# A change to a kernel

A Trainium2 kernel in Tile. Each change is traced through the code before it is run; then its result is given, and at the end why.

## The inputs

From the reference program:

~~~python
D_MODEL = 2048
BATCH = 1
SEQ = 512
DEPTH = 1
D_MIX = D_MODEL
D_SGU = D_MIX // 2
D_NA = D_MIX - D_SGU
SGU_CHUNK = 128
SGU_GROUP = 128
SGU_GROUPS = D_SGU // SGU_GROUP
NA_HEAD_DIM = 64
NA_HEADS = D_NA // NA_HEAD_DIM
GRID_W = 64
NA_KH_MAX = 8
NA_KW = 16
NA_QC = 16
NA_KC = NA_QC + NA_KW
IN_SPLITS = (D_SGU, 2 * D_SGU, 3 * D_SGU, 3 * D_SGU + D_NA, 3 * D_SGU + 2 * D_NA, 3 * D_SGU + 3 * D_NA)
D_IN = 3 * D_SGU + 4 * D_NA
DEEPNORM_ALPHA = (2 * DEPTH) ** 0.25
DEEPNORM_BETA = (8 * DEPTH) ** -0.25
ADA_SCALE = 0.1
LN_EPS = 1e-5
kernel_name = "hybrid_sgu_natten_deepnorm_adaln"
_first_inputs = setup_inputs
_narrow_inputs = setup_inputs
_drawn_inputs = setup_inputs
def setup_inputs(seed: int = 0) -> dict:
    key = jax.random.key(seed)
    ks = jax.random.split(key, 14)
    f32 = jnp.float32
    n = lambda k, s: jax.random.normal(k, s, f32)
    return {
        "x": n(ks[0], (BATCH, SEQ, D_MODEL)),
        "c": n(ks[1], (BATCH, D_MODEL)),
        "w_ada": n(ks[2], (DEPTH, D_MODEL, 3 * D_MODEL)) * (D_MODEL ** -0.5) * ADA_SCALE,
        "b_ada": n(ks[3], (DEPTH, 3 * D_MODEL)) * 0.01,
        "w_in": n(ks[4], (DEPTH, D_MODEL, D_IN)) * (D_MODEL ** -0.5),
        "sgu_norm_g": 1.0 + 0.02 * n(ks[5], (DEPTH, D_SGU)),
        "sgu_norm_b": 0.02 * n(ks[6], (DEPTH, D_SGU)),
        "w_spatial": n(ks[7], (DEPTH, SGU_GROUPS, SGU_CHUNK, SGU_CHUNK)) * (SGU_CHUNK ** -0.5),
        "b_spatial": 1.0 + 0.02 * n(ks[8], (DEPTH, SGU_GROUPS, SGU_CHUNK)),
        "rpb": 0.1 * n(ks[9], (DEPTH, NA_HEADS, 2 * NA_KH_MAX - 1, 2 * NA_KW - 1)),
        "w_out": n(ks[10], (DEPTH, D_MIX, D_MODEL)) * (D_MIX ** -0.5) * DEEPNORM_BETA,
        "ln_g": 1.0 + 0.02 * n(ks[11], (DEPTH, D_MODEL)),
        "ln_b": 0.02 * n(ks[12], (DEPTH, D_MODEL)),
    }
def setup_inputs(seed=0):
    import zlib
    import numpy as np
    out = dict(_first_inputs(seed))
    spreads = {}
    factors = {'b_ada': 8.0,
     'sgu_norm_g': 8.0,
     'sgu_norm_b': 8.0,
     'b_spatial': 8.0,
     'rpb': 8.0,
     'ln_g': 2.905,
     'ln_b': 2.906}
    for name, (base, spread) in spreads.items():
        noise = np.random.default_rng([zlib.crc32(name.encode()), seed]).standard_normal(out[name].shape)
        drawn = base * np.exp(spread * noise) if base else spread * noise
        out[name] = __import__('jax').numpy.asarray(drawn.astype(out[name].dtype))
    for name, factor in factors.items():
        out[name] = (out[name] * factor).astype(out[name].dtype)
    return out
def setup_inputs(seed=0):
    out = dict(_narrow_inputs(seed))
    wider = {'sgu_norm_g': 5.23,
     'sgu_norm_b': 5.03,
     'b_spatial': 5.85,
     'rpb': 4.42,
     'ln_g': 3.27,
     'ln_b': 3.27}
    for name, times in wider.items():
        mean = out[name].mean()
        out[name] = (mean + times * (out[name] - mean)).astype(out[name].dtype)
    return out
def setup_inputs(seed=0):
    import zlib
    import numpy as np
    out = dict(_drawn_inputs(seed))
    spreads = {}
    factors = {}
    for name, (base, spread) in spreads.items():
        noise = np.random.default_rng([zlib.crc32(name.encode()), seed]).standard_normal(out[name].shape)
        drawn = base * np.exp(spread * noise) if base else spread * noise
        out[name] = __import__('jax').numpy.asarray(drawn.astype(out[name].dtype))
    for name, factor in factors.items():
        out[name] = (out[name] * factor).astype(out[name].dtype)
    return out
~~~

## The kernel

This version passes the check below. Parts that the changes do not touch are left out, as marked.

~~~python
from contextlib import ExitStack
import concourse.bass as bass
import concourse.tile as tile
from concourse import mybir
from concourse.masks import make_identity
from concourse._compat import with_exitstack
F32 = mybir.dt.float32
F32R = mybir.dt.float32r
AF = mybir.ActivationFunctionType
ALU = mybir.AluOpType
AX = mybir.AxisListType
PSUM = bass.MemoryType.PSUM
P = 128
D = 2048
T = 512
NK = D // P
NT = T // P
ALPHA = 2.0 ** 0.25
EPS = 1e-5
DH = 64
RPB_LEN = 512
# ... lines 22 to 33 stand in the diff
QUERIES = [(0, 192), (64, 320), (192, 448), (320, 512)]
SLOTS = [0, 192, 448, 704, 896]
def run(main, side, pace=1, start=0):
    for i, _ in enumerate(main):
        if i >= start:
            for _ in range(int((i - start + 1) / pace) - int((i - start) / pace)):
                next(side, None)
    for _ in side:
        pass
@with_exitstack
def hybrid_kernel(ctx: ExitStack, tc: tile.TileContext, x, c, w_ada, b_ada_cols, b_gate, w_in,
                  sgu_g, sgu_b, w_sp, b_sp, rpb, band_mask, w_out, ln_g, ln_b, out):
    nc = tc.nc
    pin = tc.keep_in_program_order
    const = ctx.enter_context(tc.tile_pool(name="const", bufs=1))
# ... lines 49 to 55 stand in the diff
        pool = rings[ring][turn[0] % 5 == 0 if len(rings[ring]) > 1 else 0]
        return pool.tile([P, T], F32, name="ps" + ring, tag=ring)
    x_v = x.rearrange("(n p) d -> n p d", p=P)
    out_v = out.rearrange("(n p) d -> n p d", p=P)
    w_in_v = w_in.rearrange("(k p) n -> p k n", p=P)
    w_out_v = w_out.rearrange("(k p) n -> p k n", p=P)
    w_ada_v = w_ada.rearrange("(k p) n -> p k n", p=P)
    c_sb = const.tile([P, NK], F32, name="c_sb")
# ... lines 64 to 66 left out
    nc.vector.tensor_scalar(out=bada[:, 1, :], in0=bada[:, 1, :], scalar1=1.0, scalar2=None, op0=ALU.add)
    one = const.tile([P, 1], F32, name="one")
    nc.vector.memset(one, 1.0)
    mask = const.tile([P, 160], F32, name="mask")
    nc.scalar.dma_start(out=mask, in_=band_mask)
    nc.scalar.activation(out=c_sb, in_=c_sb, func=AF.Silu)
# ... lines 73 to 76 left out
    h_hi = const.tile([P, NK, T], F32R, name="h_hi")
    h_lo = const.tile([P, NK, T], F32R, name="h_lo")
    gate1 = const.tile([P, D], F32, name="gate1")
    def tok(t):
        return slice(t * P, (t + 1) * P)
    def rsqrt_var(var, n, rstd):
        t = wst.tile([P, n], F32, name="vareps", tag="vareps", bufs=2)
        nc.vector.tensor_scalar(out=t, in0=var, scalar1=EPS, scalar2=None, op0=ALU.add)
        nc.gpsimd.tensor_tensor(out=rstd, in0=t, in1=mhalf[:, :n], op=ALU.pow)
    plan = []
    loaded = []
    ready = []
# ... lines 89 to 95 stand in the diff
    def gate_part(step):
# ... lines 97 to 103 stand in the diff
                ada_before.pop(0)
            elif w_room and (not ada_before or ada_before[0] > at[0]):
                load_w()
            else:
                return
    def load_w():
        what = plan[at[0]]
# ... lines 111 to 117 stand in the diff
            raw = wst.tile([P, 1024], F32, name="raw", tag="raw", bufs=RAW)
            o = 0
# ... lines 120 to 133 stand in the diff
                                           op0=ALU.mult, op1=ALU.add)
            return
        _, k0, pieces, lo = what
        shape = [P, 1024]
        if len(plan) - 6 < at[1] <= len(plan) - 2:
# ... lines 139 to 154 stand in the diff
        col, o = i * P if chan_major else part.start, 0
        for w in widths:
            if col < w:
                break
            col, o = col - w, o + 2 * w
        cs = slice(o + kl * w + col, o + kl * w + (col + P if chan_major else part.stop))
        if chan_major:
            trip = ((hi[:, cs], h_hi[:, kk, :]), (hi[:, cs], h_lo[:, kk, :]), (lo[:, cs], h_hi[:, kk, :]))
        else:
            t_hi, t_lo = h_hi[:, kk, of(i)], h_lo[:, kk, of(i)]
            trip = ((t_hi, hi[:, cs]), (t_hi, lo[:, cs]), (t_lo, hi[:, cs]))
        for j, (a, b) in enumerate(trip):
            nc.tensor.matmul(ps, lhsT=a, rhs=b, start=first and j == 0, stop=last and j == 2)
    def mm_vz(ps, wl, i, kl, first, last):
        if i >= 2:
            mm3(ps, wl, i, kl, True, first, last)
            return
        hi, lo, k0, (w, _) = wl
        cs = slice(kl * w, (kl + 1) * w)
        for t in range(2):
            a_hi, a_lo = [h[:, k0 + kl, tok(2 * i + t)] for h in (h_hi, h_lo)]
            for j, (a, b) in enumerate(((a_hi, hi), (a_hi, lo), (a_lo, hi))):
                nc.tensor.matmul(ps[:, t * w:(t + 1) * w], lhsT=a, rhs=b[:, cs], start=first and t == 0 and j == 0,
                                 stop=last and t == 1 and j == 2)
    def project(kind, evac):
        pss = [bank("m") for _ in range(4)]
        for ch in range(8):
            wl = next_w()
            for i in range(4):
                for kl in range(2):
                    ends = ch + kl == 0, ch == 7 and kl == 1
                    if kind == "vz":
                        mm_vz(pss[i], wl, i, kl, *ends)
                    else:
                        mm3(pss[i], wl, i, kl, kind == "c", *ends)
# ... lines 190 to 203 stand in the diff
    for step in range(32):
        plan.insert(first_gate + (step // 2) * 5 + 3 * (step % 2), step)
    for col in (COL_V, COL_U, COL_ZA):
        plan_group(w_in_v, [(col + 512, 512)], EVEN, "dve")
    for cg in range(4):
        plan_group(w_out_v, [(cg * 512, 512)], [8, 10, 12, 14, 0, 2, 4, 6], "dve")
# ... lines 210 to 215 stand in the diff
        return spool.tile([P, 1024], dtype, name="s", tag=f"s{i}")
    def four(*rooms):
# ... lines 218 to 225 stand in the diff
        def load_ada(tiles):
            k0, nk, j0, step = ada_plan[ada_at[0]]
            ada_at[0] += 1
            w = nk * P
            wt = ph1.tile([P, step, 2, w], F32, name="wada", tag="ada", bufs=ADA)
            for s in range(2):
                nc.sync.dma_start(out=wt[:, :, s, :],
                                  in_=w_ada_v[:, j0:j0 + step, s * D + k0 * P:s * D + k0 * P + w])
# ... lines 234 to 250 stand in the diff
                    cj = c_sb[:, j:j + 1]
                    acc = part[j % 2]
                    if j < 2:
                        nc.vector.tensor_scalar(out=acc, in0=wt[:, j - j0], scalar1=cj, scalar2=None, op0=ALU.mult)
                    else:
# ... lines 256 to 280 stand in the diff
                for kk in range(k0, k0 + nk):
                    make_h(kk, k0 < 2)
                    yield
        prep = prepare()
        def advance(n):
            for _ in range(n):
                next(prep, None)
        mv = ph1.tile([P, NT, 2], F32, name="mv")
        rstd = ph1.tile([P, NT], F32, name="rstd")
        for n in range(NT):
            for i in range(0, D, 1024):
                nc.sync.dma_start(out=xt[:, n, i:i + 1024], in_=x_v[n][:, i:i + 1024])
        def first_norm(n):
            xn = xt[:, n, :]
            st = ph1.tile([P, 4, 6], F32, name="st", tag="st", bufs=2)
            for i in range(4):
                nc.vector.bn_stats(out=st[:, i, :], in_=xn[:, i * 512:(i + 1) * 512])
            nc.vector.bn_aggr(out=mv[:, n, :], in_=st)
            nc.gpsimd.tensor_scalar(out=mv[:, n, 0:1], in0=mv[:, n, 0:1], scalar1=-1.0, scalar2=0.0, op0=ALU.mult, op1=ALU.add)
            nc.gpsimd.tensor_scalar(out=rstd[:, n:n + 1], in0=mv[:, n, 1:2], scalar1=1.0, scalar2=EPS, op0=ALU.mult, op1=ALU.add)
            nc.gpsimd.tensor_tensor(out=rstd[:, n:n + 1], in0=rstd[:, n:n + 1], in1=mhalf[:, 0:1], op=ALU.pow)
            for q in range(4):
# ... lines 303 to 309 stand in the diff
                yield
        for n in range(NT - 1):
            for _ in first_norm(n):
                pass
# ... lines 314 to 378 stand in the diff
        hs = slice(half * 512, (half + 1) * 512)
        wsT, bs, sv = [t.rearrange("p (g q) -> p g q", g=4) for t in (wsT, bs, sv)]
        nc.scalar.dma_start(out=gB, in_=sgu_g[:, hs].to_broadcast([P, 512]))
        nc.scalar.dma_start(out=bB, in_=sgu_b[:, hs].to_broadcast([P, 512]))
        nc.scalar.dma_start(out=wsT, in_=w_sp[:, half * 4:(half + 1) * 4, :])
        nc.scalar.dma_start(out=bs, in_=b_sp[:, hs].rearrange("o (g p) -> o g p", g=4).to_broadcast([P, 4, P]))
        for n in range(4):
            mvs = wst.tile([P, 4, 2], F32, name="mvs", tag="mvs", bufs=2)
            rs = wst.tile([P, 4], F32, name="rss", tag="rss", bufs=2)
            st = wst.tile([P, 4, 6], F32, name="sts", tag="sts", bufs=2)
            for g in range(4):
                nc.vector.bn_stats(out=st[:, g, :], in_=v[n][:, tok(g)])
                nc.vector.bn_aggr(out=mvs[:, g, :], in_=st[:, g, :])
            rsqrt_var(mvs[:, :, 1], 4, rs)
            yield
            for g in range(4):
                nc.vector.tensor_scalar(out=v[n][:, tok(g)], in0=v[n][:, tok(g)], scalar1=mvs[:, g, 0:1],
                                        scalar2=rs[:, g:g + 1], op0=ALU.subtract, op1=ALU.mult)
            nc.gpsimd.tensor_tensor(out=v[n], in0=v[n], in1=gB, op=ALU.mult)
            nc.gpsimd.tensor_tensor(out=v[n], in0=v[n], in1=bB, op=ALU.add)
            yield
        yield
        for g in range(4):
            ps = bank()
            for n in range(4):
                nc.tensor.matmul(ps[:, tok(n)], lhsT=v[n][:, tok(g)], rhs=wsT[:, g, :], start=True, stop=True)
            nc.vector.tensor_tensor(out=sv, in0=ps.rearrange("p (n q) -> p n q", n=4),
                                    in1=bs[:, g:g + 1, :].to_broadcast([P, 4, P]), op=ALU.add)
# ... lines 407 to 416 stand in the diff
        def f(i, ps):
            pr = i % 2
            for hd in range(2):
                own, other = half[hd], half[1 - hd]
                if i < 2:
                    t = k2[:, 2 * pr + hd, :]
                    nc.scalar.copy(out=t[own], in_=ps[own])
                    nc.scalar.copy(out=t[other], in_=ps[own])
                    nc.vector.tensor_tensor(out=klo[own, 2 * pr + hd, :], in0=ps[own], in1=t[own].bitcast(F32), op=ALU.subtract)
                else:
                    t = q2[:, 2 * pr + hd, :]
                    nc.scalar.copy(out=t[own], in_=ps[own])
                    nc.vector.tensor_tensor(out=t[other], in0=ps[own], in1=t[own].bitcast(F32), op=ALU.subtract)
        return f
    def y_slot(qi, pr):
        return y_b[qi // 2][(qi % 2) * 2 + pr]
    def evac_vz(qi, vb):
        def f(i, ps):
            if i >= 2:
                nc.scalar.activation(out=y_slot(qi, i - 2), in_=ps, func=AF.Silu)
            else:
                nc.scalar.copy(out=vb[:, 2 * i:2 * i + 2, :], in_=ps.rearrange("p (t c) -> p t c", t=2))
        return f
    v_hi = att.tile([P, 4, 4, P], F32R, name="v_hi", bufs=1)
    v_lo = att.tile([P, 4, 4, 64], F32R, name="v_lo", bufs=1)
    nc.vector.memset(v_hi[:, :, :, 64:].bitcast(F32), 1.0)
    klo = att.tile([P, 4, T], F32R, name="klo", bufs=1)
    for hd in range(2):
        nc.gpsimd.memset(klo[64 - 64 * hd:128 - 64 * hd, hd::2, :].bitcast(F32), 0.0)
    def attention(qi, kq, vb):
        k2, klo, q2 = kq
        def scores(pr, hd, s, top):
            h = 2 * pr + hd
            tt = att.tile([P, 256], F32, name="tt", tag="tt")
            nc.scalar.dma_start(out=tt, in_=rpb[qi * 4 + h])
            bm = att.tile([P, 640], F32, name="bm", tag="bm", bufs=2)
            for o, j0, n in ((0, 64, 192), (192, 0, 256), (448, 0, 192)):
                bmv, ttv = [t.rearrange("p (j r) -> p j r", r=4) for t in (bm[:, o:o + n], tt[:, j0:j0 + n])]
                nc.gpsimd.tensor_tensor(out=bmv, in0=ttv, in1=mask[:, o // 4:(o + n) // 4].rearrange("p (j o) -> p j o", o=1)
                                        .to_broadcast([P, n // 4, 4]), op=ALU.add)
            yield
            for half in range(2):
                ps = bank()
                o = SLOTS[2 * half]
                for t in range(2 * half, 2 * half + 2):
                    po = ps[:, SLOTS[t] - o:SLOTS[t + 1] - o]
# ... lines 463 to 465 left out
                nc.vector.scalar_tensor_tensor(out=s[:, o:o + 448], in0=ps[:, :448], scalar=DH ** -0.5,
                                               in1=bm[:, 192 * half:192 * half + 448], op0=ALU.mult, op1=ALU.add)
# ... lines 468 to 470 left out
            nc.gpsimd.tensor_copy(out=ends(top), in_=ends(s))
            yield
        def ends(a):
            n = a.shape[-1] // 64
            return a.rearrange("p (i k) -> p i k", k=64)[:, 0:n:n - 1]
        def maxima(top, out):
            nc.vector.transpose(out, top)
            r = att.tile([P, 32], F32, name="r", tag="rr", bufs=1)
            nc.vector.tensor_reduce(out=r, in_=out.rearrange("p (b k) -> p b k", k=32), axis=AX.X, op=ALU.max)
            yield
            g = att.tile([32, 4, 32], F32, name="g", tag="g", bufs=1)
            for q in range(4):
                nc.vector.tensor_copy(out=g[:, q], in_=r[32 * q:32 * q + 32])
            m = att.tile([P, 32], F32, name="m", tag="m", bufs=1)
# ... lines 485 to 487 left out
            nc.scalar.copy(out=top.rearrange("p (b k) -> p b k", k=32), in_=m.rearrange("p (b o) -> p b o", o=1).to_broadcast([P, 32, 32]))
# ... lines 489 to 492 left out
        def shift(s, m):
            twice = s[:, 64:832].rearrange("p (i b k) -> p i b k", i=3, b=2)
            mid = m[:, 64:448].rearrange("p (i o k) -> p i o k", i=3, o=1).to_broadcast([P, 3, 2, P])
            nc.gpsimd.tensor_tensor(out=twice, in0=twice, in1=mid, op=ALU.subtract)
            nc.gpsimd.tensor_tensor(out=ends(s), in0=ends(s), in1=ends(m), op=ALU.subtract)
        def values(pr, hd, hi, lo, sums):
            h = 2 * pr + hd
            ps = bank()
            for t in range(4):
                q, sl = slice(*QUERIES[t]), slice(SLOTS[t], SLOTS[t + 1])
                nc.tensor.matmul(ps[:, q], lhsT=v_hi[:, t, h, :], rhs=hi[:, sl], start=t == 0, stop=False, skip_group_check=True)
                nc.tensor.matmul(ps[0:64, q], lhsT=v_lo[:, t, h, :], rhs=hi[:, sl], start=False, stop=False, skip_group_check=True)
                nc.tensor.matmul(ps[:, q], lhsT=v_hi[:, t, h, :], rhs=lo[:, sl], start=False, stop=t == 3, skip_group_check=True)
            nc.vector.transpose(sums, ps[64:128])
            return ps
        vv = vb.rearrange("p t (h c) -> p t h c", h=4)
        nc.scalar.copy(out=v_hi[:, :, :, 0:64], in_=vv)
        nc.vector.tensor_tensor(out=v_lo, in0=vv, in1=v_hi[:, :, :, 0:64].bitcast(F32), op=ALU.subtract)
        for pr in range(2):
            last = qi == 3 and pr == 1
            sc = [room(0), att.tile([P, 1024], F32, name="s", tag="vb", bufs=1) if last else room(1)]
            sc = [t[:, :SLOTS[4]] for t in sc]
            x = att.tile([P, 2, 2 * T], F32, name="x", tag="hi", bufs=1)
            for hd in range(2):
                yield from scores(pr, hd, sc[hd], x[:, 0, hd * T:(hd + 1) * T])
            yield from maxima(x[:, 0], x[:, 1])
            for hd in range(2):
                shift(sc[hd], x[:, 1, hd * T:(hd + 1) * T])
                yield
            prob = []
            hi = att.tile([P, 2, 2 * T], F32R, name="hi", tag="hi", bufs=1)
            for hd, sh in enumerate(sc):
                hih, loh = hi[:, hd, :SLOTS[4]], room((2, 0 if last else 3)[hd], F32R)[:, :SLOTS[4]]
                prob.append((hih, loh))
                nc.scalar.activation(out=sh, in_=sh, func=AF.Exp)
                yield
                nc.scalar.copy(out=hih, in_=sh)
                yield
                nc.gpsimd.tensor_tensor(out=loh, in0=sh, in1=hih.bitcast(F32), op=ALU.subtract)
# ... lines 532 to 534 left out
            w = att.tile([P, T], F32, name="w", tag="w", bufs=1)
            pss = []
            for hd in range(2):
                pss.append(values(pr, hd, *prob[hd], w[64 * hd:64 * hd + 64]))
                yield
            rec = att.tile([P, 16, 1], F32, name="rec", tag="r", bufs=1)
            nc.vector.reciprocal(out=rec, in_=w.rearrange("p (b k) -> p b k", k=32)[:, :, 0:1])
            wide = att.tile([P, T], F32, name="wide", tag="hi", bufs=1)
            nc.scalar.copy(out=wide.rearrange("p (b k) -> p b k", k=32), in_=rec.to_broadcast([P, 16, 32]))
            yield
            nc.vector.transpose(w, wide)
            for hd in range(2):
                wh = w[64 * hd:64 * hd + 64]
                nc.vector.tensor_tensor(out=wh, in0=pss[hd][0:64], in1=wh, op=ALU.mult)
            yield
            nc.gpsimd.tensor_tensor(out=y_slot(qi, pr), in0=w, in1=y_slot(qi, pr), op=ALU.mult)
            yield
    def kq_tile():
        return (att.tile([P, 4, T], F32R, name="k2", tag="k2", bufs=1), klo,
# ... lines 554 to 575 stand in the diff
        def both():
            yield from project("vz", evac_vz(qi, vb))
            yield from project("c", evac_kq(next_kq))
        next_kq = kq = kq_tile()
        run(both(), side, *PACES[qi - 1])
    def gate_sum(pool):
        ones = pool.tile([P, P], F32R, name="ones")
        nc.vector.memset(ones.bitcast(F32), 1.0)
        for i in range(4):
            part = gate1[:, i * T:(i + 1) * T]
            hi, lo = [pool.tile([P, T], F32R, name=f"g{n}", tag=f"g{n}", bufs=2) for n in ("hi", "lo")]
            nc.scalar.copy(out=hi, in_=part)
            nc.vector.tensor_tensor(out=lo, in0=part, in1=hi.bitcast(F32), op=ALU.subtract)
            yield
            pg = bank()
            nc.tensor.matmul(pg, lhsT=ones, rhs=hi, start=True, stop=False)
            nc.tensor.matmul(pg, lhsT=ones, rhs=lo, start=False, stop=True)
            nc.vector.tensor_scalar(out=part, in0=pg, scalar1=1.0, scalar2=None, op0=ALU.add)
            yield
    last_att = attention(3, kq, vb)
    v1, y_a1 = [], []
    def gelu_to(tiles, rooms):
        def f(i, ps):
            if i % 2 == 0:
                tiles.extend(four(rooms[i // 2]))
            nc.scalar.activation(out=tiles[i], in_=ps, func=AF.Gelu)
        return f
    def last_two():
        yield from project("t", gelu_to(v1, (1, 3)))
        yield from project("c", gelu_to(y_a1, (0, 2)))
    run(last_two(), last_att, *PACES[3])
    att_ctx.close()
    with tc.tile_pool(name="sg1", bufs=1) as sg:
        gtiles = [sg.tile([P, 512], F32, name=f"sgp{i}") for i in range(5)]
        def gate_and_sgu():
            yield from sgu(1, v1, y_a1, *gtiles)
            yield from gate_sum(sg)
        def evac_za(i, ps):
            zt = sg.tile([P, T], F32, name="zt", tag="zt", bufs=2)
            nc.scalar.activation(out=zt, in_=ps, func=AF.Silu)
            nc.vector.tensor_tensor(out=y_a1[i], in0=y_a1[i], in1=zt, op=ALU.mult)
        run(project("c", evac_za), gate_and_sgu(), *PACE_GATE)
        for i, y in enumerate(y_b[0] + y_b[1] + y_a0 + y_a1):
            hi, lo = h_hi[:, i, :], h_lo[:, i, :]
            nc.scalar.copy(out=hi, in_=y)
            nc.vector.tensor_tensor(out=lo, in0=y, in1=hi.bitcast(F32), op=ALU.subtract)
    mid.close()
    with tc.tile_pool(name="ph3", bufs=1) as ph3:
        xr = ph3.tile([P, NT, D], F32, name="xr")
        for n in range(NT):
# ... lines 626 to 630 left out
        st = ph3.tile([P, NT, 5, 6], F32, name="st3")
        mv = ph3.tile([P, NT, 2], F32, name="mv3")
        rs = ph3.tile([P, NT], F32, name="rs3")
        hold[0] = ph3
        def evac_o(t, c0, ps, n):
            cs = slice(c0, c0 + ps.shape[-1])
            tmp = ph3.tile([P, T], F32, name="tmpo", tag="tmpo", bufs=2)[:, :ps.shape[-1]]
            nc.vector.tensor_tensor(out=tmp, in0=ps, in1=gate1[:, cs], op=ALU.mult)
            nc.vector.scalar_tensor_tensor(out=xr[:, t, cs], in0=xr[:, t, cs], scalar=ALPHA, in1=tmp, op0=ALU.mult, op1=ALU.add)
            nc.vector.bn_stats(out=st[:, t, n, :], in_=xr[:, t, cs])
        def finish(t):
            nc.vector.bn_aggr(out=mv[:, t, :], in_=st[:, t, :5 if t == NT - 1 else 4])
            rsqrt_var(mv[:, t, 1:2], 1, rs[:, t:t + 1])
            nb = ph3.tile([P, 1], F32, name="nb", tag="nb", bufs=2)
            nc.vector.scalar_tensor_tensor(out=nb, in0=mv[:, t, 0:1], scalar=-1.0, in1=rs[:, t:t + 1], op0=ALU.mult, op1=ALU.mult)
            half = SPLIT[t] // 2
            cs = slice(2 * half, D)
            nc.scalar.activation(out=xr[:, t, cs], in_=xr[:, t, cs], func=AF.Identity, scale=rs[:, t:t + 1], bias=nb)
            nc.gpsimd.tensor_tensor(out=xr[:, t, cs], in0=xr[:, t, cs], in1=gl[:, cs], op=ALU.mult)
            nc.gpsimd.tensor_tensor(out=xr[:, t, cs], in0=xr[:, t, cs], in1=bl[:, cs], op=ALU.add)
            for i in range(2):
                ds = slice(i * half, (i + 1) * half)
                nc.vector.scalar_tensor_tensor(out=xr[:, t, ds], in0=xr[:, t, ds], scalar=mv[:, t, 0:1], in1=gl[:, ds],
                                               op0=ALU.subtract, op1=ALU.mult)
                nc.vector.scalar_tensor_tensor(out=xr[:, t, ds], in0=xr[:, t, ds], scalar=rs[:, t:t + 1], in1=bl[:, ds],
                                               op0=ALU.mult, op1=ALU.add)
                nc.sync.dma_start(out=out_v[t][:, ds], in_=xr[:, t, ds])
            nc.sync.dma_start(out=out_v[t][:, cs], in_=xr[:, t, cs])
        def out_w(ch):
            wl = next_w()
            return wl[:2] + (2 * ch,) + wl[3:]
        WHOLE, HALVES = [slice(0, T)], [slice(0, T // 2), slice(T // 2, T)]
        for cg in range(4):
            last = cg == 3
            parts = [HALVES if last and t == NT - 1 else WHOLE for t in range(NT)]
            pss = [[bank("m")[:, :p.stop - p.start] for p in parts[t]] for t in range(NT)]
# ... lines 667 to 669 left out
            def evac(t, i):
                evac_o(t, cg * T + parts[t][i].start, pss[t][i], cg + i)
            early = 2 if last else 8
            for ch in range(early):
                wl = out_w(ch)
# ... lines 675 to 694 left out
        for o, first, n, edge in ((0, 0, 24, range(8)), (24, -8, 32, ()), (56, -8, 24, range(8, 16))):
# ... lines 696 to 731 left out
def kernel(**inputs):
# ... lines 733 to 738 left out
    for name in _INS:
        a = _np.ascontiguousarray(laid[name])
        arrays[f"in_{name}_dram"] = a
        args.append(nc.dram_tensor(f"in_{name}_dram", a.shape, mybir.dt.from_np(a.dtype), kind="ExternalInput").ap())
    args.append(nc.dram_tensor("out_0_dram", (512, 2048), F32, kind="ExternalOutput").ap())
# ... lines 744 to 748 left out
~~~

## The check

Each version is built for the chip and then run in the instruction-level simulator with its race detector on. The run must end, and the outputs must be finite and agree with the reference within bounds. A version can fail by a data race, a semaphore race, a deadlock, NaN or inf, wrong values, a read of memory that it has not written, or a refusal by the build. The simulator fills memory that was never written with NaN and refuses most reads of bytes that still belong to an earlier tile. Tile gives a tile its slot at its first write; tiles of one tag take their slots in the order in which the code first writes them, while other ready work may be reordered; a deadlock over slots is found when the kernel is built.

## Change 1, to the kernel above

~~~diff
--- before.py
+++ after.py
@@ -22,12 +22,16 @@
 COL_U, COL_V, COL_ZA = 0, 1024, 2048
 COL_Q, COL_K, COL_VB, COL_ZB = 3072, 4096, 5120, 6144
 RAW = 4
+RAWG = 2
 ADA = 6
-AHEAD = 2
-ORDER = [[3, 0, 1, 2], [2, 0, 1, 3], [0, 2, 3, 1], [1, 2, 3, 0], [0, 1, 3, 2], [2, 0, 3, 1], [1, 0, 3, 2], [2, 0, 1, 3]]
-FIRST = [0, 0, 0, 1, 2, 5, 6, 7, 9, 12, 12]
-POINTS = [0, 0, 0, 2, 3, 4, 5, 6, 12, 12, 13]
+SETS = 3
+V, U, ZA, VZ0, KQ0 = range(5)
+SEGMENTS = [([0], [VZ0, V, U, ZA, KQ0]), ([1], [VZ0, V, U, ZA, KQ0]), ([2], [VZ0, V, U, ZA, KQ0]), ([3], [VZ0, V, U, ZA, KQ0]),
+            ([4, 5], [VZ0, V, U, ZA, KQ0]), ([6, 7], [KQ0, V, U, VZ0, ZA])]
+BEFORE_LAST = 5 * 6
+AHEAD, PER_PAIR = 16, 16
 LASTS = [0, 0, 1, 1, 1, 1, 1, 0, 1, 0]
+PACE_FIRST = (1.5, 18)
 PACES = [(1.2, 2.95), (1.2, 3.15), (1.2, 3.3), (1.2, 3.15)]
 PACE_GATE = (1.6, 2)
 SPLIT = [1280, 1280, 1280, 1536]
@@ -49,7 +53,8 @@
     wst = ctx.enter_context(tc.tile_pool(name="wst", bufs=3))
     ps_m = ctx.enter_context(tc.tile_pool(name="ps_m", bufs=4, space=PSUM))
     ps_x = ExitStack()
-    rings = {"x": [ps_x.enter_context(tc.tile_pool(name="ps_x", bufs=4, space=PSUM))], "m": [ps_m]}
+    ps_a = ps_x.enter_context(tc.tile_pool(name="ps_a", bufs=1, space=PSUM))
+    rings = {"x": [ps_x.enter_context(tc.tile_pool(name="ps_x", bufs=2, space=PSUM))], "m": [ps_m]}
     turn = [0]
     def bank(ring="x"):
         turn[0] += ring == "m"
@@ -89,7 +94,7 @@
     at = [0, 0]
     ada_before, ada_tiles, ada_load = [], [], [None]
     hold = [None]
-    depth = [AHEAD + 1]
+    depth = [SETS]
     def plan_group(src, pieces, ks, lo):
         for k0 in ks:
             plan.append((src, k0, pieces, lo))
@@ -97,7 +102,9 @@
         return step // 2, slice((step % 2) * 1024, (step % 2 + 1) * 1024)
     def pump():
         while True:
-            w_room = at[0] < len(plan) and len(loaded) < RAW
+            gate = at[0] < len(plan) and isinstance(plan[at[0]], int)
+            room = (RAWG if gate else RAW) - sum(g == gate for g, _ in loaded)
+            w_room = at[0] < len(plan) and room > 0
             a_room = bool(ada_before) and len(ada_tiles) < ADA
             if a_room and (ada_before[0] <= at[0] or not w_room):
                 ada_load[0](ada_tiles)
@@ -111,7 +118,7 @@
         at[0] += 1
         if isinstance(what, int):
             j, cs = gate_part(what)
-            raw = wst.tile([P, 1024], F32, name="rawg", tag="raw", bufs=RAW)
+            raw = hold[0].tile([P, 1024], F32, name="rawg", tag="rawg", bufs=RAWG)
             nc.sync.dma_start(out=raw, in_=w_ada_v[:, j, 2 * D + cs.start:2 * D + cs.stop])
         else:
             src, k0, pieces, _ = what
@@ -120,14 +127,14 @@
             for c0, w in pieces:
                 nc.sync.dma_start(out=raw[:, o:o + 2 * w].rearrange("p (k w) -> p k w", k=2), in_=src[:, k0:k0 + 2, c0:c0 + w])
                 o += 2 * w
-        loaded.append(raw)
+        loaded.append((isinstance(what, int), raw))
     def split_w():
         pump()
         if not loaded:
             load_w()
         what = plan[at[1]]
         at[1] += 1
-        raw = loaded.pop(0)
+        raw = loaded.pop(0)[1]
         if isinstance(what, int):
             j, cs = gate_part(what)
             nc.vector.scalar_tensor_tensor(out=gate1[:, cs], in0=raw, scalar=c_sb[:, j:j + 1], in1=gate1[:, cs],
@@ -139,16 +146,21 @@
             hi = hold[0].tile(shape, F32R, name="khi", tag="khi", bufs=4)
             low = hold[0].tile(shape, F32R, name="klo", tag="klo", bufs=4)
         else:
-            hi = wst.tile(shape, F32R, name="whi", tag="whi", bufs=AHEAD + 1)
-            low = wst.tile(shape, F32R, name="wlo", tag="wlo", bufs=AHEAD + 1)
+            if at[1] <= BEFORE_LAST and at[1] % (SETS + 1) == 0:
+                hi, low = [hold[0].tile(shape, F32R, name=n, tag="extra", bufs=2) for n in ("xhi", "xlo")]
+            else:
+                hi = wst.tile(shape, F32R, name="whi", tag="whi", bufs=SETS)
+                low = wst.tile(shape, F32R, name="wlo", tag="wlo", bufs=SETS)
         nc.scalar.copy(out=hi, in_=raw)
         eng = nc.gpsimd if lo == "pool" else nc.vector
         eng.tensor_tensor(out=low, in0=raw, in1=hi.bitcast(F32), op=ALU.subtract)
         ready.append((hi, low, k0, [w for _, w in pieces]))
+    def next_ws(n):
+        while at[1] < len(plan) and len(ready) < depth[0] + (at[1] < BEFORE_LAST):
+            split_w()
+        return [ready.pop(0) for _ in range(n)]
     def next_w():
-        while at[1] < len(plan) and len(ready) < depth[0]:
-            split_w()
-        return ready.pop(0)
+        return next_ws(1)[0]
     def mm3(ps, wl, i, kl, chan_major, first, last, part=slice(0, T), of=lambda i: slice(i, T, 4)):
         hi, lo, k0, widths = wl
         kk = k0 + kl
@@ -190,14 +202,15 @@
                 if ch == 7:
                     evac(i, pss[i])
                 yield
-    KQ = [[(COL_K + q * 256, 256), (COL_Q + q * 256, 256)] for q in range(4)]
-    VZ = [[(COL_VB + q * 256, 256), (COL_ZB + q * 256, 256)] for q in range(4)]
+    KQS = [[(COL_K + q * 256, 256), (COL_Q + q * 256, 256)] for q in range(4)]
+    VZS = [[(COL_VB + q * 256, 256), (COL_ZB + q * 256, 256)] for q in range(4)]
     EVEN = list(range(0, NK, 2))
-    for k, order in zip(EVEN, ORDER):
+    firsts = {V: [(COL_V, 512)], U: [(COL_U, 512)], ZA: [(COL_ZA, 512)], VZ0: VZS[0], KQ0: KQS[0]}
+    for pairs, order in SEGMENTS:
         for q in order:
-            plan_group(w_in_v, VZ[0] if q == 3 else [((COL_V, COL_U, COL_ZA)[q], 512)], [k], "pool")
-    for q in range(4):
-        for pieces in ([VZ[q]] if q else []) + [KQ[q]]:
+            plan_group(w_in_v, firsts[q], [2 * pair for pair in pairs], "pool")
+    for q in range(1, 4):
+        for pieces in (VZS[q], KQS[q]):
             for k in EVEN:
                 plan_group(w_in_v, pieces, [k], "pool" if k == 12 else "dve")
     first_gate = len(plan) - 48
@@ -210,6 +223,14 @@
     ya = ctx.enter_context(tc.tile_pool(name="ya", bufs=1))
     y_a0 = ya.tile([P, 4, T], F32, name="y_a0")
     y_a0 = [y_a0[:, i, :] for i in range(4)]
+    res = []
+    def vz_products(wl, last, evac=None):
+        for i in range(4):
+            for kl in range(2):
+                mm_vz(res[i], wl, i, kl, False, last and kl == 1)
+            if last:
+                evac(i, res[i])
+            yield
     mid = ExitStack()
     spool = mid.enter_context(tc.tile_pool(name="spool", bufs=1))
     def room(i, dtype=F32):
@@ -218,8 +239,11 @@
         return [t[:, i * T:(i + 1) * T] for t in map(room, rooms) for i in range(2)]
     acc_v = four(0, 1)
     acc_z = four(2, 3)
-    accs = [(acc_v, False), (y_a0, True), (acc_z, True)]
+    yb = mid.enter_context(tc.tile_pool(name="yb", bufs=1))
+    y_b = [[t[:, i, :] for i in range(4)] for t in [yb.tile([P, 4, T], F32, name=f"y_b{i}") for i in range(2)]]
+    accs = {V: (acc_v, False), U: (y_a0, True), ZA: (acc_z, True), KQ0: (y_b[1], True)}
     with tc.tile_pool(name="ph1", bufs=1) as ph1:
+        hold[0] = ph1
         ada_groups = [(0, 1), (1, 1)] + [(k, 2) for k in EVEN[1:]]
         ada_plan = [(k0, nk, j0, 4 // nk) for k0, nk in ada_groups for j0 in range(0, NK, 4 // nk)]
         ada_at = [0]
@@ -234,17 +258,19 @@
             tiles.append(wt)
         ada_load[0] = load_ada
         for k0, nk in ada_groups:
-            ada_before += [2 * k0] * (4 * nk)
+            ada_before += [2 if k0 == 1 else 5 * k0 // 2] * (4 * nk)
         def ada_next():
             if not ada_tiles:
                 pump()
             return ada_tiles.pop(0)
         modc = ph1.tile([P, 2, NK], F32, name="modc")
         xt = ph1.tile([P, NT, D], F32, name="xt")
+        scratch = [gate1[:, i * T:(i + 1) * T] for i in range(4)]
+        acc_ps = [ps_a.tile([P, T], F32, name=f"ada{i}") for i in range(2)]
         def ada_dve(k0, nk):
             w = nk * P
             step = 4 // nk
-            part = [ph1.tile([P, 2, 2 * P], F32, name="acc_ada", tag="acc_ada", bufs=4)[:, :, :w] for _ in range(2)]
+            part = [t[:, :2 * w].rearrange("p (s w) -> p s w", s=2) for t in acc_ps]
             for j0 in range(0, NK, step):
                 wt = ada_next()
                 for j in range(j0, j0 + step):
@@ -256,25 +282,27 @@
                         nc.vector.scalar_tensor_tensor(out=acc, in0=wt[:, j - j0], scalar=cj, in1=acc, op0=ALU.mult, op1=ALU.add)
                 pump()
                 yield
-            nc.vector.tensor_tensor(out=acc, in0=acc, in1=part[0], op=ALU.add)
-            pc = bank()[:, :2 * nk].rearrange("p (s k) -> p s k", s=2)
+            even, both = [scratch[i][:, :2 * w].rearrange("p (s w) -> p s w", s=2) for i in range(2)]
+            nc.scalar.copy(out=even, in_=part[0])
+            nc.vector.tensor_tensor(out=both, in0=part[1], in1=even, op=ALU.add)
+            pc = acc_ps[0][:, T - 2:] if nk == 1 else bank()[:, :2 * nk]
+            pc = pc.rearrange("p (s k) -> p s k", s=2)
             for s in range(2):
                 for i in range(nk):
-                    nc.tensor.matmul(pc[:, s, i:i + 1], lhsT=acc[:, s, i * P:(i + 1) * P], rhs=one, start=True, stop=True)
+                    nc.tensor.matmul(pc[:, s, i:i + 1], lhsT=both[:, s, i * P:(i + 1) * P], rhs=one, start=True, stop=True)
             nc.vector.tensor_tensor(out=modc[:, :, k0:k0 + nk], in0=pc, in1=bada[:, :, k0:k0 + nk], op=ALU.add)
             yield
         def make_h(kk, direct=False):
             xn = xt[:, :, kk * P:(kk + 1) * P]
-            hf = ph1.tile([P, NT, P], F32, name="hf", tag="hf", bufs=2)
             h_hi_k, h_lo_k = [h[:, kk, :].rearrange("p (n k) -> p n k", n=NT) for h in (h_hi, h_lo)]
             sc, bi = modc[:, 1, kk:kk + 1], modc[:, 0, kk:kk + 1]
             if direct:
                 nc.scalar.activation(out=h_hi_k, in_=xn, func=AF.Identity, scale=sc, bias=bi)
-                pin(nc.vector.tensor_scalar(out=hf, in0=xn, scalar1=sc, scalar2=bi, op0=ALU.mult, op1=ALU.add))
+                pin(nc.vector.tensor_scalar(out=xn, in0=xn, scalar1=sc, scalar2=bi, op0=ALU.mult, op1=ALU.add))
             else:
-                nc.scalar.activation(out=hf, in_=xn, func=AF.Identity, scale=sc, bias=bi)
-                nc.scalar.copy(out=h_hi_k, in_=hf)
-            nc.vector.tensor_tensor(out=h_lo_k, in0=hf, in1=h_hi_k.bitcast(F32), op=ALU.subtract)
+                nc.scalar.activation(out=xn, in_=xn, func=AF.Identity, scale=sc, bias=bi)
+                nc.scalar.copy(out=h_hi_k, in_=xn)
+            nc.vector.tensor_tensor(out=h_lo_k, in0=xn, in1=h_hi_k.bitcast(F32), op=ALU.subtract)
         def prepare():
             for k0, nk in ada_groups:
                 yield from ada_dve(k0, nk)
@@ -303,7 +331,7 @@
                 cs = slice(q * T, (q + 1) * T)
                 nc.gpsimd.tensor_scalar(out=xn[:, cs], in0=xn[:, cs], scalar1=mv[:, n, 0:1], scalar2=rstd[:, n:n + 1],
                                         op0=ALU.add, op1=ALU.mult)
-                pt = bank().rearrange("p (i k) -> p i k", i=4)
+                pt = bank("m").rearrange("p (i k) -> p i k", i=4)
                 for i in range(4):
                     nc.tensor.transpose(pt[:, i, :], xn[:, q * T + i * P:q * T + (i + 1) * P], ident)
                 nc.scalar.copy(out=xn[:, cs].rearrange("p (i k) -> p i k", i=4), in_=pt)
@@ -314,65 +342,70 @@
         lasts = first_norm(NT - 1)
         for what in LASTS:
             next(prep if what else lasts, None)
-        depth[0] = 3
-        while at[1] < 2:
-            split_w()
-        res = [bank("m") for _ in range(4)]
-        sums = [None] * 4
-        def evac(q, i, first):
+        res += [bank("m") for _ in range(4)]
+        turn[0] = 4
+        def sum_evac(q, i, ps, first):
             acc = accs[q][0][i]
             if first:
-                nc.scalar.copy(out=acc, in_=sums[i])
+                nc.scalar.copy(out=acc, in_=ps)
+            elif q in (ZA, KQ0):
+                part = scratch[2 + i % 2]
+                nc.scalar.copy(out=part, in_=ps)
+                nc.gpsimd.tensor_tensor(out=acc, in0=part, in1=acc, op=ALU.add)
             else:
-                nc.vector.tensor_tensor(out=acc, in0=sums[i], in1=acc, op=ALU.add)
-        def joined(pair):
-            return 0 <= pair < len(ORDER) - 1 and ORDER[pair][-1] == ORDER[pair + 1][0]
-        def one_group(pair, n):
-            q = ORDER[pair][n]
-            begins, ends = not (n == 0 and joined(pair - 1)), not (n == 3 and joined(pair))
-            wl = next_w()
-            for i in range(4):
-                if begins and q < 3:
-                    sums[i] = bank()
+                nc.vector.tensor_tensor(out=acc, in0=ps, in1=acc, op=ALU.add)
+        def sums(q, wls, i, first):
+            ps = bank()
+            for n, wl in enumerate(wls):
                 for kl in range(2):
-                    if q == 3:
-                        mm_vz(res[i], wl, i, kl, False, pair == len(ORDER) - 1 and kl == 1)
-                    else:
-                        mm3(sums[i], wl, i, kl, accs[q][1], begins and kl == 0, ends and kl == 1)
-                if q < 3 and ends:
-                    evac(q, i, pair == 0 or pair == 1 and not begins)
-                yield
-        def group(pair):
-            for n in range(4):
-                yield from one_group(pair, n)
-        def first_group():
-            wz, wv = next_w(), next_w()
+                    mm3(ps, wl, i, kl, accs[q][1], n + kl == 0, n == len(wls) - 1 and kl == 1)
+                if n < len(wls) - 1:
+                    yield
+            sum_evac(q, i, ps, first)
+            yield
+        def first_segment():
+            wz, wv = next_ws(2)
             for i in range(4):
                 mm_vz(res[i], wz, i, 0, True, False)
-            for i in range(3):
-                sums[i] = bank()
-                mm3(sums[i], wv, i, 0, False, True, False)
+            two = [bank() for _ in range(2)]
+            for i in range(2):
+                mm3(two[i], wv, i, 0, False, True, False)
             advance(6)
             for i in range(4):
                 mm_vz(res[i], wz, i, 1, False, False)
             yield
-            for i in range(4):
-                if i == 3:
-                    sums[i] = bank()
-                    mm3(sums[i], wv, i, 0, False, True, False)
-                mm3(sums[i], wv, i, 1, False, False, True)
-                evac(0, i, True)
-                yield
-            for n in (2, 3):
-                yield from one_group(0, n)
-        for pair in range(len(ORDER)):
-            depth[0] = 2 if 0 < pair < len(ORDER) - 1 else AHEAD + 1
-            points = POINTS if pair else FIRST
-            for i, _ in enumerate(group(pair) if pair else first_group()):
-                advance(points.count(i))
+            for i in range(2):
+                mm3(two[i], wv, i, 1, False, False, True)
+                sum_evac(V, i, two[i], True)
+                yield
+            for i in range(2, 4):
+                yield from sums(V, [wv], i, True)
+            for q in SEGMENTS[0][1][2:]:
+                wls = next_ws(1)
+                for i in range(4):
+                    yield from sums(q, wls, i, True)
+        def segment(s):
+            pairs, order = SEGMENTS[s]
+            for q in order:
+                if q == VZ0:
+                    for _ in pairs:
+                        yield from vz_products(next_w(), False)
+                else:
+                    wls = next_ws(len(pairs))
+                    for i in range(4):
+                        yield from sums(q, wls, i, False)
+        steps, taken, total = 0, 0, 11 * (len(EVEN) - 1)
+        for s in range(len(SEGMENTS) - 1):
+            for _ in (segment(s) if s else first_segment()):
+                steps += 1
+                at_least = steps * 11 / AHEAD if steps <= AHEAD else 11 + (steps - AHEAD) * 11 / PER_PAIR
+                while taken < min(total, int(at_least)):
+                    advance(1)
+                    taken += 1
+        advance(total)
     ps_x.close()
-    rings["x"][0] = ctx.enter_context(tc.tile_pool(name="ps_x2", bufs=3, space=PSUM))
-    rings["m"].append(ctx.enter_context(tc.tile_pool(name="ps_m5", bufs=1, space=PSUM)))
+    ps_x = ExitStack()
+    rings["x"][0] = ps_x.enter_context(tc.tile_pool(name="ps_x1", bufs=4, space=PSUM))
     nc.gpsimd.memset(gate1, 0.0)
     nc.scalar.dma_start(out=gate1[0:1, :], in_=b_gate)
     def sgu(half, v, y, gB, bB, wsT, bs, sv):
@@ -407,10 +440,9 @@
             yg = y[g].rearrange("p (q n) -> p n q", n=4)
             nc.vector.tensor_tensor(out=yg, in0=sv, in1=yg, op=ALU.mult)
             yield
-    yb = mid.enter_context(tc.tile_pool(name="yb", bufs=1))
-    y_b = [[t[:, i, :] for i in range(4)] for t in [yb.tile([P, 4, T], F32, name=f"y_b{i}") for i in range(2)]]
     att_ctx = ExitStack()
     att = att_ctx.enter_context(tc.tile_pool(name="att", bufs=2))
+    hold[0] = att
     def evac_kq(kq):
         k2, klo, q2 = kq
         half = [slice(0, 64), slice(64, 128)]
@@ -554,22 +586,34 @@
                 att.tile([P, 4, T], F32R, name="q2", tag="q2", bufs=1))
     def vb_tile():
         return att.tile([P, 4, 256], F32, name="vb", tag="vb", bufs=1)
-    vb = vb_tile()
-    for i in range(4):
-        evac_vz(0, vb)(i, res[i])
-    def gating0():
-        for n in range(4):
-            nc.scalar.activation(out=acc_v[n], in_=acc_v[n], func=AF.Gelu)
-        for n in range(4):
-            nc.scalar.activation(out=y_a0[n], in_=y_a0[n], func=AF.Gelu)
-        yield
-        yield from sgu(0, acc_v, y_a0, *y_b[1], y_b[0][3])
-        for n in range(4):
-            nc.scalar.activation(out=acc_z[n], in_=acc_z[n], func=AF.Silu)
-            nc.vector.tensor_tensor(out=y_a0[n], in0=y_a0[n], in1=acc_z[n], op=ALU.mult)
-            yield
-    kq = kq_tile()
-    run(project("c", evac_kq(kq)), gating0())
+    vb, kq = vb_tile(), kq_tile()
+    def last_segment():
+        pairs, order = SEGMENTS[-1]
+        for q in order:
+            pss = None if q == VZ0 else [bank() for _ in range(4)]
+            for n, pair in enumerate(pairs):
+                wl, last = next_w(), n == len(pairs) - 1
+                if q == VZ0:
+                    yield from vz_products(wl, last, evac_vz(0, vb))
+                    continue
+                for i in range(4):
+                    for kl in range(2):
+                        mm3(pss[i], wl, i, kl, accs[q][1], n + kl == 0, last and kl == 1)
+                    if last:
+                        acc = accs[q][0][i]
+                        nc.vector.tensor_tensor(out=acc, in0=pss[i], in1=acc, op=ALU.add)
+                        if q == KQ0:
+                            evac_kq(kq)(i, acc)
+                        elif q == ZA:
+                            nc.scalar.activation(out=acc, in_=acc, func=AF.Silu)
+                            nc.vector.tensor_tensor(out=y_a0[i], in0=y_a0[i], in1=acc, op=ALU.mult)
+                        else:
+                            nc.scalar.activation(out=acc, in_=acc, func=AF.Gelu)
+                    yield
+    run(last_segment(), sgu(0, acc_v, y_a0, *y_b[1], y_b[0][3]), *PACE_FIRST)
+    ps_x.close()
+    rings["x"][0] = ctx.enter_context(tc.tile_pool(name="ps_x2", bufs=3, space=PSUM))
+    rings["m"].append(ctx.enter_context(tc.tile_pool(name="ps_m5", bufs=1, space=PSUM)))
     for qi in range(1, 4):
         side = attention(qi - 1, kq, vb)
         vb = vb_tile()
~~~

### Trace

1. The diff, hunk by hunk.
 - Constants: `RAWG`, `SETS = 3`, segments, paces.
 - PSUM: `ps_a` (2 tiles), `ps_x` 2 banks, `ps_m` 4.
 - `depth` is 3.
 - `pump`/`load_w`: gate raws move to tag `rawg` in `hold[0]`, and `loaded` holds pairs.
 - `split_w`: tag `extra`. New `next_ws`.
 - Plan: five groups per pair, with KQ0 among them. New `vz_products`.
 - `yb` opens before `ph1`, and `accs` gains KQ0 in `y_b[1]`.
 - `ada_before` thresholds change, and `gate1` serves as `scratch`.
 - ADA sums go to PSUM, and `pc` sits in `acc_ps[0]` for nk == 1.
 - `make_h` works in place in `xt`.
 - Norm transposes use ring "m".
 - Segment generators with new pacing.
 - `ps_x1` has 4 banks; `hold[0] = att`.
 - `last_segment` runs beside `sgu`, then `ps_x2` and `ps_m5` open.

2. PSUM banks. In ph1: 2 + 2 + 4 = 8. Then 4 + 4 = 8, then 4 + 3 + 1 = 8. Each `ps_x.close()` precedes the next pool. The names `ada0` and `ada1` differ, as `sgp{i}` do, so they are separate slots.

3. Gate raws. Plan length before the inserts is 40 + 48 = 88, so `first_gate` is 40. Could one load while `hold[0]` is ph1? At the end of ph1 30 sets are consumed and at most 3 are ready, so at[1] <= 33; with 4 raws at[0] <= 37 < 40. The last gate sits at 40 + 75 + 3 = 118, inside the weights of q = 3, which are split before `att_ctx.close()`. `loaded` stays in plan order, and an empty list always leaves room. Closed.

4. Weight slots. Splits 4, 8, ..., 28 use `extra` (two slots, hi and lo); the rest of the first 33 rotate over three `whi`/`wlo`. Up to split 30, four sets exist.
 - First trip: `next_ws(2)` fills 1..4 and pops 1, 2. The next call comes after all their products, and splits 5 and 6 take the slots of 1 and 2.
 - Segment 4: ZA fills 27..30. Split 29 takes 25's slot and 30 takes 26's, both finished in U.
 - KQ0's call splits 31 into 27's slot, after ZA.
 - The last segment begins with 31 ready and splits 32 and 33 into the slots of 29 and 30.
 No set is overwritten before its products in program order.

5. Is h written before it is read? `prepare` takes 6 steps for each of k = 0 and 1 (4 + 1 + 1), and 11 for each later pair (8 + 1 + 2). `LASTS` holds six ones, so h[0] is made; `advance(6)` makes h[1] before the `kl = 1` products.
 - First segment steps: 1 + 2 + 2 + 12 = 17; at step 16, 11 are taken, so pair 1 is ready.
 - Segments 1 to 3 have 20 steps each. Segment 2 begins after step 37 (25 taken, 22 needed). Segment 3 begins after 57 (39, 33 needed).
 - Segment 4 begins after 77: 11 + 61·11/16 = 52.9, so 52; pair 4 needs 44. Pair 5 needs 55. VZ0 of pair 4 covers steps 78 to 81, and at 81 the count is int(55.69) = 55, before pair 5's first product.
 - The segment ends at step 117, past 77 taken, and `advance(total)` finishes anything left.
 It is tight, but it holds.

6. In-place `make_h`. h[0] is made after three steps of `lasts`, and columns 0:128 belong to q = 0, already transposed. Later kk touch other columns. The direct form reads `xn` on ScalarE and then rewrites it on VectorE; tracking orders this write after read. The overlap is exact, not partial, so the 2×_2P warning on shifted overlaps does not apply.

7. ADA in PSUM. `scalar_tensor_tensor` has `wt` from SBUF and `acc` from PSUM, with fp32 output. Would the final sum take two PSUM inputs? The Trainium skill's PSUM page says a second PSUM tensor input reads as zeros. Here `nc.scalar.copy(out=even, in_=part[0])` moves one to SBUF first, and `both` goes to SBUF for TensorE.
 With nk = 1 the parts use columns 0..255 and `pc` uses 510..511. Those matmuls each have `start=True`, and the bits they clear do not affect data that VectorE wrote. The accesses to one tile are ordered. Width for nk = 2 is 512 = T.

8. The two "x" banks in ph1. `two` holds both until step 2 and the second until step 3. No `bank()` comes from `prepare` then, since k = 1 uses `acc_ps[0]`. The first `pc = bank()` is prep step 9, at step 14. In segment 4, `sums` holds one bank over a yield and `pc` needs one more: 2. Closed.

9. `scratch` in `gate1`. Parts 0 and 1 serve ADA; 2 and 3 serve ZA/KQ0 sums, copied out of PSUM by ScalarE so GpSimd sees only SBUF. The `memset` of `gate1` and the `b_gate` DMA follow all of that, and gate step 0 is split only later. KQ0 and the others are first written with `first=True` copies.

10. Last segment. Main yields: KQ0 0..7, V 8..15, U 16..23, VZ0 24..31, ZA 32..39. `sgu` starts at 18, after the Gelu of V (12..15) and after `evac_kq` has read `y_b[1]` (4..7), which becomes gB, bB, wsT, bs. VZ0 writes `y_b[0][0]` and `[1]`; `sv` is `y_b[0][3]`. U's Gelu ends at 23, before `sgu` multiplies into `y_a0`. `evac_kq` with an SBUF input subtracts two operands from the same half, so the quadrants match.

11. Can the four "x" banks deadlock? `sgu` takes its first bank in its 10th step, at int((i-17)/1.5) = 10, so i = 32. First writes then run z0, s0, z1, z2, s1, z3, s2, s3. s0 and s1 are freed by their own adds. At s2 (after i = 35) z0..z3 are all live, and z0 is released only by the add at i = 36. Does that add need s2? It needs pair 7's products into z0, which are not first writes of the tag, weights already split, and `acc_z`. None depends on s2. This work is ready and may go ahead, so s2 gets z0's slot. The `y_a0` product after it is not needed for the release. No cycle.

12. Ring "m": 16 tiles of transposes use it before `res`, and all four `lasts` steps precede `res`. `turn[0] = 4` makes the next project take turn 5 from `ps_m5`, then 6 to 8 from `ps_m`, after `res` is evacuated in VZ0.

13. SBUF bytes per partition in the attention phase.
 - const about 75,200; wst 40,960 + about 400.
 - ya 8,192; spool 16,384; yb 16,384: about 157,500 together.
 - att: 8192 + 4096 + 3·8192 + 4096 + 2048 + 5120 + 128 + 512 + 128 + 2048 + 64 + 8192 = 59,200. `rawg` adds 8,192.
 Total is about 224,900. ph1 comes to 157,500 + 24,576 + 32,768 + 8,192 + small, about 223,500. The Trainium skill's SBUF page gives 229,376 active and about 212,992 after the descriptor scratch. The earlier version already needs about 216,700, so the full scratch cannot be reserved here. About 4.4 KiB remain against the active size. The exact limit is not in the printed lines.

14. Weighing. The riskiest access is pair 5's read of h[10], h[11], closed by `at_least` reaching 55 at step 81. The next is s2's wait for a bank, closed by the independence of z0's evacuation. The space limit stays the main uncertainty. No fault was found; the forecast is a pass.

Verdict before the run: it passes the check (chance of passing: 82 in 100).

### Result

The version passed the check. It also gave the right result on a Trainium2 chip.

## Why change 1 passed

A near version deadlocked:

~~~text
DeadlockException: Deadlock detected!
Tile psx_414 (needed by I-415, InstMatmult from kernel.py::291) is waiting for a slot of tag 'x' of pool 'ps_x' (bufs=2); all of that tag's slots are held by psx_376, psx_377.
Tile whi_485 (needed by I-487, InstTensorCopy from kernel.py::154) is waiting for a slot of tag 'whi' (without tag= or offset=, a tile's tag is its name) of pool 'wst' (bufs=3); all of that tag's slots are held by whi_339, whi_346, whi_350.
[cut]
~~~

From that version to this one:

~~~diff
--- before.py
+++ after.py
@@ -286,5 +286,6 @@
             nc.scalar.copy(out=even, in_=part[0])
             nc.vector.tensor_tensor(out=both, in0=part[1], in1=even, op=ALU.add)
-            pc = bank()[:, :2 * nk].rearrange("p (s k) -> p s k", s=2)
+            pc = acc_ps[0][:, T - 2:] if nk == 1 else bank()[:, :2 * nk]
+            pc = pc.rearrange("p (s k) -> p s k", s=2)
             for s in range(2):
                 for i in range(nk):
~~~

The tightest place is `first_segment`. `two = [bank() for _ in range(2)]` fills both slots of `ps_x` with sums left open over `advance(6)`. They close only with the `kl = 1` products, which read h[1]. `make_h(1)` needs `modc`, and `modc` needs `pc`.

In the near version `pc` came from `bank()` for every group, so h[1] waited for a third slot while both holders waited for h[1]. The message matches: psx_414, needed by an `InstMatmult`, waits on `ps_x` (bufs=2), held by psx_376 and psx_377, likely `pc` against `two`. The `whi_485` wait is likely a consequence, since no weight set is released while the products stand still.

`pc = acc_ps[0][:, T - 2:] if nk == 1 else bank()[:, :2 * nk]` breaks the ring. `acc_ps[0]` already has its own bank in `ps_a`. For nk == 1 the partial sums fill columns 0 to 255 and `pc` uses 510 and 511. The `start=True` of those matmuls clears bits, not data, by the Trainium skill's PSUM page, and VectorE's sums do not depend on the bits. Later groups take `bank()` only after `two` is evacuated.

The rule is from code and message: work that every holder of a full tag waits for must not need a slot of that tag.

The trace in hindsight. The forecast was right. Step 8 decided it: both "x" banks are held through the first `advance(6)`, and "k = 1 uses `acc_ps[0]`". One false step. Step 10: "`sgu` starts at 18"; `int(1 / 1.5)` is 0, so the first `next(side)` comes after i = 19, still after `evac_kq` at 4 to 7. The first `pc = bank()` at step 14, the 55 of step 5 and the sum of 59,200 recount correctly. The build settles the space doubt of step 13, whose total exceeds the page's figure after scratch, and the bank order of step 11, which rested on other ready work going ahead.

To carry over. When a change cuts a PSUM ring and keeps accumulations open across a helper call, list every bank that the helper takes before those accumulations can close, and give any such result a bank outside the full ring.
